# A change to a kernel

A Trainium2 kernel in Tile for eight cores. Each change is traced through the code before it is run; then its result is given, and at the end why.

## The inputs

From the reference program:

~~~python
D_MODEL = 1024
BATCH = 1
SEQ = 512
DEPTH = 2
CHUNK = 64
HEAD_DIM = 64
A_HEADS = 8
A_LEFT_CHUNKS = 8
A_BAND = (A_LEFT_CHUNKS + 1) * CHUNK
REL_CLIP = 128
A_WIDTH = A_HEADS * HEAD_DIM
B_HEADS = 8
B_KV_HEADS = 2
B_WINDOW = 128
B_LEFT_CHUNKS = B_WINDOW // CHUNK - 1
B_BAND = (B_LEFT_CHUNKS + 1) * CHUNK
B_WIDTH = B_HEADS * HEAD_DIM
B_KV_WIDTH = B_KV_HEADS * HEAD_DIM
N_BRANCHES = 2
IN_COLS = 3 * A_WIDTH + B_WIDTH + 2 * B_KV_WIDTH + N_BRANCHES * D_MODEL
D_FF = 2816
N_EXPERTS = 8
TOP_K = 2
D_FF_EXPERT = 1408
N_DENSE = (DEPTH + 1) // 2
N_MOE = DEPTH // 2
EPS = 1e-6
NEG_INF = -1e30
kernel_name = "hybrid_chunk_relpos_swa_sink_moe"
_drawn_inputs = setup_float32
def setup_float32(seed: int = 0) -> dict:
    key = jax.random.key(0)
    ks = jax.random.split(key, 20)
    def nrm(k, shape, scale):
        return jax.random.normal(k, shape, jnp.float32) * scale
    return {
        "x": nrm(ks[0], (BATCH, SEQ, D_MODEL), 1.0),
        "norm_mix": 1.0 + nrm(ks[1], (DEPTH, D_MODEL), 0.05),
        "w_in": nrm(ks[2], (DEPTH, D_MODEL, IN_COLS), D_MODEL ** -0.5),
        "b_gate": nrm(ks[3], (DEPTH, N_BRANCHES * D_MODEL), 0.1),
        "rel_bias": nrm(ks[4], (DEPTH, A_HEADS, 2 * REL_CLIP + 1), 0.1),
        "sinks": nrm(ks[5], (DEPTH, B_HEADS), 0.5),
        "w_branch_a": nrm(ks[6], (DEPTH, A_WIDTH, D_MODEL), A_WIDTH ** -0.5),
        "w_branch_b": nrm(ks[7], (DEPTH, B_WIDTH, D_MODEL), B_WIDTH ** -0.5),
        "w_out": nrm(ks[8], (DEPTH, D_MODEL, D_MODEL), D_MODEL ** -0.5),
        "norm_ffn": 1.0 + nrm(ks[9], (DEPTH, D_MODEL), 0.05),
        "ffn_w_gate": nrm(ks[10], (N_DENSE, D_MODEL, D_FF), D_MODEL ** -0.5),
        "ffn_w_up": nrm(ks[11], (N_DENSE, D_MODEL, D_FF), D_MODEL ** -0.5),
        "ffn_w_down": nrm(ks[12], (N_DENSE, D_FF, D_MODEL), D_FF ** -0.5),
        "w_router": nrm(ks[13], (N_MOE, D_MODEL, N_EXPERTS), D_MODEL ** -0.5),
        "moe_w_gate": nrm(ks[14], (N_MOE, N_EXPERTS, D_MODEL, D_FF_EXPERT), D_MODEL ** -0.5),
        "moe_w_up": nrm(ks[15], (N_MOE, N_EXPERTS, D_MODEL, D_FF_EXPERT), D_MODEL ** -0.5),
        "moe_w_down": nrm(ks[16], (N_MOE, N_EXPERTS, D_FF_EXPERT, D_MODEL), D_FF_EXPERT ** -0.5),
        "norm_final": 1.0 + nrm(ks[17], (D_MODEL,), 0.05),
    }
def setup_float32(seed=0):
    import zlib
    import numpy as np
    out = dict(_drawn_inputs(seed))
    spreads = {}
    factors = {'b_gate': 3.989, 'rel_bias': 2.921, 'sinks': 3.804}
    for name, (base, spread) in spreads.items():
        noise = np.random.default_rng([zlib.crc32(name.encode()), seed]).standard_normal(out[name].shape)
        drawn = base * np.exp(spread * noise) if base else spread * noise
        out[name] = __import__('jax').numpy.asarray(drawn.astype(out[name].dtype))
    for name, factor in factors.items():
        out[name] = (out[name] * factor).astype(out[name].dtype)
    return out
def setup_inputs():
    return {k: jnp.asarray(v).astype(jnp.bfloat16) for k, v in setup_float32(0).items()}
~~~

## The kernel

This version passes the check below. Lines that stand in the diff are not repeated here, as marked.

~~~python
from concourse import mybir, bass
from concourse.masks import make_identity
from concourse.kernels.custom_comms.mesh import tile_mesh_allgather_device, tile_mesh_alltoall_device
BF = mybir.dt.bfloat16
F16 = mybir.dt.float16
F32 = mybir.dt.float32
ACT = mybir.ActivationFunctionType
OP = mybir.AluOpType
AX = mybir.AxisListType
G = [list(range(8))]
W8 = ("core_a", "core_b", "hbm")
C = 160
EPS = 1e-6
NEG = -1e30
def input_shard_spec():
    return {
        "x": (None, W8, None),
        "rel_bias": (None, W8, None),
        "sinks": (None, W8),
        "ffn_w_gate": (None, None, W8),
        "ffn_w_up": (None, None, W8),
        "ffn_w_down": (None, W8, None),
        "moe_w_gate": (None, W8, None, None),
        "moe_w_up": (None, W8, None, None),
        "moe_w_down": (None, W8, None, None),
    }
def kernel(tc, ins, outs):
    nc = tc.nc
    pe, dve, act, pool, sp = nc.tensor, nc.vector, nc.scalar, nc.gpsimd, nc.sync
    with tc.sbuf_pool(name="wts", bufs=1) as wp, tc.sbuf_pool(name="cst", bufs=1) as cp, \
            tc.sbuf_pool(name="wrk", bufs=1) as sb, tc.psum_pool(name="ps", bufs=8) as pp, \
# ... lines 32 to 40 stand in the diff
        act.dma_start(out=gstg[32:40], in_=ins["norm_final"].rearrange("(k p) -> k p", p=128))
        sp.dma_start(out=gstg[40:44], in_=ins["b_gate"].rearrange("l (b r) -> (l b) r", b=2)[:, bass.ds(pid * 128, 128)])
        wqk, wv, wgt, wab, wo = [], [], [], [], []
        NOSYNC = mybir.DependencyInfo(mybir.DependencyClass.NoSync, mybir.DependencyReason.DATA)
        SYNC = mybir.DependencyInfo(mybir.DependencyClass.Sync, mybir.DependencyReason.DATA)
        hist = []
# ... lines 47 to 54 stand in the diff
                tc.add_manual_dep(d.ins, anchor[0].ins.name, SYNC, reason="window")
                anchor[0] = None
            hist.append(d)
        def load_qkv(l):
            wqk.append(wp.tile([128, 8, 256], BF, name=f"wqk{l}", tag="wqk"))
            wv.append(wp.tile([128, 8, 128], BF, name=f"wv{l}", tag="wv"))
            win = ins["w_in"][l].rearrange("(k p) c -> p k c", p=128)
            for t, c0, src in (
                (wqk[l], 0, pid * 64), (wqk[l], 64, pid * 64 + 1536),
                (wqk[l], 128, pid * 64 + 512), (wqk[l], 192, (pid // 4) * 64 + 2048),
                (wv[l], 0, pid * 64 + 1024), (wv[l], 64, (pid // 4) * 64 + 2176),
            ):
                ld(t[:, :, c0:c0 + 64], win[:, :, bass.ds(src, 64)])
        def load_g(l):
            wgt.append(wp.tile([128, 8, 256], BF, name=f"wgt{l}", tag="wgt"))
            win = ins["w_in"][l].rearrange("(k p) c -> p k c", p=128)
            for b in range(2):
                for h in range(2):
                    ld(wgt[l][:, 4 * h:4 * h + 4, b * 128:(b + 1) * 128], win[:, 4 * h:4 * h + 4, bass.ds(pid * 128 + (2304 + b * 1024), 128)])
        def load_ab(l):
            wab.append(wp.tile([128, 8, 1024], BF, name=f"wab{l}", tag="wab"))
# ... lines 76 to 103 stand in the diff
            for f in range(0, 11, 2):
# ... lines 105 to 131 stand in the diff
        for l in range(2):
            dve.tensor_copy(extt[:, l, 257:384], rbt[:, l, 256:257].to_broadcast([1, 127]))
            dve.tensor_copy(crow[:, l], rbt[:, l, 256:257].to_broadcast([1, 128]))
        act.dma_start(out=ext[:].rearrange("l c -> (l c)").unsqueeze(0), in_=extt[:].rearrange("o l c -> o (l c)"))
        dT = cp.tile([128, 2, 256], BF, name="dT")
        with nc.allow_non_contiguous_dma(reason="toeplitz"):
            e = ext[:]
            src = bass.AP(tensor=e.tensor, offset=e.offset + 1, ap=[[1, 128], [384, 2], [1, 256]])
            act.dma_start(out=dT[:], in_=src)
        for l in range(2):
            dve.memset(dT[0:64, l, 0:64], NEG)
# ... lines 143 to 149 stand in the diff
        slope = cp.tile([128, 1], F32, name="slope")
        pidv = dve.partition_id()
        dve.tensor_copy(slope[:], sl8[:, bass.ds(pidv, 1)])
        bB = []
        for l in range(2):
            t = cp.tile([128, 193], BF, name=f"bB{l}")
            dve.tensor_scalar(t[:, 0:192], it2[:], slope[:], None, OP.mult)
            dve.memset(t[0:64, 128:192], NEG)
# ... lines 158 to 164 stand in the diff
        pool.iota(iop[:], [[1, 128]], base=0, channel_multiplier=-1, allow_small_or_imprecise_dtypes=True)
        ltri = cp.tile([128, 128], BF, name="ltri")
        dve.tensor_scalar(ltri[:], iop[:], 0.0, None, OP.is_gt)
        iof = cp.tile([128, 128], F32, name="iof")
        pool.iota(iof[:], [[1, 128]], base=-127, channel_multiplier=1, allow_small_or_imprecise_dtypes=True)
        jdb = cp.tile([128, 128], BF, name="jdb")
# ... lines 171 to 238 stand in the diff
                     (1, 3): (3, 0), (1, 0): (3, 193), (1, 2): (4, 0), (1, 1): (4, 193)}
            seen = set()
            def bias_mm(bk, c0, n, lhsT, rhs):
# ... lines 242 to 280 stand in the diff
            act.activation(qT[:], qps[:], ACT.Copy, scale=0.125)
            dve.tensor_copy(kT[:], kps[:])
            act.copy(vT[:], vps_[:])
            for hd, i in order:
                bk, c0, n, nn, k0 = SB[(hd, i)]
                p0 = 64 * hd
                pe.matmul(bk[:, c0:c0 + n], qT[p0:p0 + 64, 128 * i:128 * i + 128], kT[p0:p0 + 64, k0:k0 + n], start=False, stop=True, skip_group_check=True)
            v = sb.tile([128, 4, 128], F16, name="v")
            vps = psum((128, 4, 128), F16)
            for t in range(4):
# ... lines 291 to 311 stand in the diff
                dve.tensor_reduce(nmx[:], bk[:, c0:c0 + nn], AX.X, OP.max, negate=True)
                P = sb.tile([128, 512], F16, name="P", bufs=4)
                sm = sb.tile([128, 1], F32, name="sm", bufs=8)
                e = act.activation(P[:, 0:nn], bk[:, c0:c0 + nn], ACT.Exp, bias=nmx[:], accum_out=sm[:])
# ... lines 316 to 322 stand in the diff
                pt = psum()
                PT = sb.tile([128, 512], F16, name="PT", bufs=3)
                blocks = []
                if hd == 1 and i > 0:
                    pe.matmul(pt[64:128, 0:128], P[:, 0:64], dg[:], start=True, stop=True, skip_group_check=True)
                    pe.matmul(pt[:, 128:256], P[:, 64:192], dg[:], start=True, stop=True, skip_group_check=True)
                    if eng is act:
                        act.copy(PT[64:128, 0:128], pt[64:128, 0:128])
                        act.copy(PT[:, 128:256], pt[:, 128:256])
                    else:
                        dve.tensor_copy(PT[64:128, 0:128], pt[64:128, 0:128])
                        dve.tensor_copy(PT[:, 128:256], pt[:, 128:256])
                    blocks = [(i - 1, 64, 0), (i, 0, 128)]
                else:
                    for j in range(n // 128):
                        pe.matmul(pt[:, j * 128:(j + 1) * 128], P[:, j * 128:(j + 1) * 128], dg[:], start=True, stop=True, skip_group_check=True)
                        blocks.append((j, 0, j * 128))
                    if eng is act:
                        act.copy(PT[:, 0:n], pt[:, 0:n])
                    else:
                        dve.tensor_copy(PT[:, 0:n], pt[:, 0:n])
                return PT, blocks
            def pv(hd, i, PT, blocks):
                p0 = 64 * hd
                for x_, (vt, r0, c) in enumerate(blocks):
# ... lines 348 to 379 stand in the diff
                dve.scalar_tensor_tensor(t1[:], gg[:, 4 * c:4 * c + 4, 1], 1.0, psb[:], OP.add, OP.mult)
# ... lines 381 to 394 stand in the diff
                    for k in range(4):
                        for j in range(4):
                            pe.matmul(po[jh][:, j], wo[l][:, 4 * c + k, (4 * jh + j) * 128:(4 * jh + j + 1) * 128], mT[c][:, k],
                                      start=(c == 0 and k == 0 and j == 0), stop=(c == 1 and k == 3), skip_group_check=True)
            xn = []
            for c in range(2):
# ... lines 401 to 466 stand in the diff
        i8 = sb.tile([64, 8], mybir.dt.uint32, name="i8")
        dve.max_with_indices(m8[:], i8[:], lg[:])
# ... lines 469 to 480 stand in the diff
        dve.tensor_scalar(cb2[:], ite[:], i8f[:, 1:2], w2[:, 1:2], OP.is_equal, OP.mult)
        cb = sb.tile([64, 8], F32, name="cb")
# ... lines 483 to 488 stand in the diff
        msh = sb.tile([128, 4], BF, name="msh")
        dve.memset(msh[:, 0:1], 0.0)
        dve.tensor_copy(msh[:, 1:2], mk[:, 0:1])
        dve.tensor_tensor(msh[:, 2:3], msh[:, 1:2], mk[:, 1:2], OP.add)
        dve.tensor_tensor(msh[:, 3:4], msh[:, 2:3], mk[:, 2:3], OP.add)
        pps = psum((128, 4))
        pe.matmul(pps[:], ltri[:], mk[:], start=True, stop=False)
        pe.matmul(pps[:], ones[:], msh[:], start=False, stop=True)
        posm = sb.tile([128, 4], F32, name="posm")
        dve.scalar_tensor_tensor(posm[:], mk[:], -1000.0, pps[:], OP.mult, OP.add)
        S = sb.tile([128, 4, 256], F16, name="S")
# ... lines 500 to 505 stand in the diff
            for k in range(k0, k0 + kn):
                for a in range(4):
                    m = pe.matmul(ps[:, k - k0], hG[k // 4][:, a, (k % 4) * 128:(k % 4 + 1) * 128], S[:, a, 0:C], start=(a == 0), stop=(a == 3))
                    first = first or m
            if k0 % 4 == 0:
                dve.tensor_copy(hg[:, k0:k0 + kn], ps[:])
# ... lines 512 to 517 stand in the diff
            dve.tensor_scalar(dgw[:, a], idh[:], cwv[:, a:a + 1], None, OP.mult)
        STw = sb.tile([128, 2, 512], F16, name="STw")
        for s in range(2):
            ps = psum()
# ... lines 522 to 528 stand in the diff
            for b, w in ((0, mg), (1, mu)):
# ... lines 530 to 537 stand in the diff
            for f in range(11):
                pe.matmul(ps[:], aM[:, f, 0:128], md[:, f, h * 512:(h + 1) * 512], start=(f == 0), stop=(f == 10))
            if h == 0:
                dve.tensor_copy(ys[:, 0:512], ps[:])
            else:
                act.copy(ys[:, 512:1024], ps[:])
        ys2 = sb.tile([128, 512], F16, name="ys2")
        ps4 = [psum() for _ in range(4)]
        for f2 in range(6):
            for h in range(2):
                for fp in range(2):
                    f = 2 * f2 + fp
                    if f < 11:
                        g = 2 * h + fp
                        pe.matmul(ps4[g][32 * g:32 * g + 32], aM[:, f, 128:160], md[:, f, h * 512:(h + 1) * 512], start=(f < 2), stop=(f >= 9), skip_group_check=True)
        for g in range(4):
            if g % 2:
                dve.tensor_copy(ys2[32 * g:32 * g + 32], ps4[g][32 * g:32 * g + 32])
            else:
                act.copy(ys2[32 * g:32 * g + 32], ps4[g][32 * g:32 * g + 32])
        def partm(j, ps):
            h = j // 4
# ... lines 560 to 573 stand in the diff
            sp.dma_start(out=ov[h], in_=og[64 * h:64 * h + 64])
~~~

## The check

Each version is built for the chip and then run in the instruction-level simulator with its race detector on. The run must end, and the outputs must be finite and agree with the reference within bounds. A version can fail by a data race, a semaphore race, a deadlock, NaN or inf, wrong values, a read of memory that it has not written, or a refusal by the build. The simulator fills memory that was never written with NaN and refuses most reads of bytes that still belong to an earlier tile. Tile gives a tile its slot at its first write; tiles of one tag take their slots in the order in which the code first writes them, while other ready work may be reordered; a deadlock over slots is found when the kernel is built.

## Change 1, to the kernel above

~~~diff
--- before.py
+++ after.py
@@ -32,9 +32,11 @@
             tc.tile_pool(name="dr", bufs=1, space=bass.MemoryType.DRAM) as dp:
         def psum(shape=(128, 512), dt=F32):
             return pp.tile(list(shape), dt, name="ps", tag="ps")
+        LNEXP = "natural_log_exp_and_others"
+        pid = sp.partition_id()
         xs = cp.tile([64, 1024], BF, name="xs")
-        sp.dma_start(out=xs[:], in_=ins["x"][0])
-        pid = sp.partition_id()
+        act.dma_start(out=xs[:], in_=ins["x"][0])
+        act.preload_act_table_set(LNEXP)
         gstg = cp.tile([44, 128], BF, name="gstg")
         act.dma_start(out=gstg[0:16], in_=ins["norm_mix"].rearrange("l (k p) -> (l k) p", p=128))
         act.dma_start(out=gstg[16:32], in_=ins["norm_ffn"].rearrange("l (k p) -> (l k) p", p=128))
@@ -47,8 +49,8 @@
         anchor = [None]
         def ld(out, in_):
             d = sp.dma_start(out=out, in_=in_)
-            if len(hist) >= 2:
-                tc.add_manual_dep(d.ins, hist[-2].ins.name, SYNC, reason="pace")
+            if len(hist) >= 3:
+                tc.add_manual_dep(d.ins, hist[-3].ins.name, SYNC, reason="pace")
             if hist:
                 tc.add_manual_dep(d.ins, hist[-1].ins.name, NOSYNC, reason="order")
             if anchor[0] is not None:
@@ -76,28 +78,30 @@
             for h in range(4):
                 for b, n in ((0, "w_branch_a"), (1, "w_branch_b")):
                     ld(wab[l][64 * b:64 * b + 64, 2 * h:2 * h + 2], ins[n][l].rearrange("(r p) d -> p r d", p=64)[:, 2 * h:2 * h + 2])
-        def load_o(l):
-            wo.append(wp.tile([128, 8, 1024], BF, name=f"wo{l}", tag="wo"))
-            for h in range(4):
-                ld(wo[l][:, 2 * h:2 * h + 2], ins["w_out"][l].rearrange("(k p) d -> p k d", p=128)[:, 2 * h:2 * h + 2])
-        def load_ffn():
-            ffw = wp.tile([128, 11 * 1024], BF, name="ffw", tag="ffmd")
-            fg = ffw[:, 0:2816].rearrange("p (k c) -> p k c", k=8)
-            fu = ffw[:, 2816:5632].rearrange("p (k c) -> p k c", k=8)
-            fd = ffw[:, 5632:8704].rearrange("p (k c) -> p k c", k=3)
+        def load_o(l, hs):
+            if len(wo) <= l:
+                wo.append(wp.tile([128, 8, 1024], BF, name=f"wo{l}", tag="wo"))
+            for h in hs:
+                ld(wo[l][:, h:h + 1], ins["w_out"][l].rearrange("(k p) d -> p k d", p=128)[:, h:h + 1])
+        ffw = wp.tile([128, 11 * 1024], BF, name="ffw", tag="ffmd")
+        fg = ffw[:, 0:2816].rearrange("p (k c) -> p k c", k=8)
+        fu = ffw[:, 2816:5632].rearrange("p (k c) -> p k c", k=8)
+        fd = ffw[:, 5632:8704].rearrange("p (k c) -> p k c", k=3)
+        def load_fgu():
             for h in range(2):
                 for t, n in ((fg, "ffn_w_gate"), (fu, "ffn_w_up")):
                     ld(t[:, 4 * h:4 * h + 4], ins[n][0].rearrange("(k p) c -> p k c", p=128)[:, 4 * h:4 * h + 4])
-            ld(fd[:, 0:2], ins["ffn_w_down"][0, 0:256].rearrange("(f p) d -> p f d", p=128))
+        def load_fd():
+            ld(fd[:, 0:1], ins["ffn_w_down"][0, 0:128].rearrange("(f p) d -> p f d", p=128))
+            ld(fd[:, 1:2], ins["ffn_w_down"][0, 128:256].rearrange("(f p) d -> p f d", p=128))
             ld(fd[0:96, 2], ins["ffn_w_down"][0, 256:352])
-            return fg, fu, fd
-        moew = {}
+        mg = wp.tile([128, 8, 1408], BF, name="mg")
+        mu = wp.tile([128, 8, 1408], BF, name="mu")
         def load_gu(ch):
-            for n, t in (("moe_w_gate", "mg"), ("moe_w_up", "mu")):
-                if t not in moew:
-                    moew[t] = wp.tile([128, 8, 1408], BF, name=t)
+            for n, t in (("moe_w_gate", mg), ("moe_w_up", mu)):
                 a, b = ((0, 256), (256, 512), (512, 768), (768, 1024), (1024, 1408))[ch]
-                ld(moew[t][:, :, a:b], ins[n][0, 0].rearrange("(k p) c -> p k c", p=128)[:, :, a:b])
+                for h in range(2):
+                    ld(t[:, 4 * h:4 * h + 4, a:b], ins[n][0, 0].rearrange("(k p) c -> p k c", p=128)[:, 4 * h:4 * h + 4, a:b])
         def load_md():
             md = wp.tile([128, 11, 1024], BF, name="md", tag="ffmd")
             mdv = ins["moe_w_down"][0, 0].rearrange("(k p) c -> p k c", p=128)
@@ -105,27 +109,93 @@
                 ld(md[:, f:f + 2], mdv[:, f:f + 2]) if f < 10 else ld(md[:, 10:11], mdv[:, 10:11])
             return md
         load_qkv(0)
+        idb = cp.tile([128, 128], BF, name="idb")
+        make_identity(nc, idb[:])
+        ones = cp.tile([128, 128], BF, name="ones")
+        dve.memset(ones[:], 1.0)
+        epst = cp.tile([128, 1], F32, name="epst")
+        dve.memset(epst[:], EPS)
+        wz = cp.tile([128, 512], BF, name="wz")
+        dve.memset(wz[:], 0.0)
+        def warm(n, cols=512):
+            if n:
+                ps = psum()
+                for _ in range(n):
+                    pe.matmul(ps[:, 0:cols], ones[:], wz[:, 0:cols], start=True, stop=True, skip_group_check=True)
+        xT = [sb.tile([128, 4, 64], F32, name=f"xT{c}", bufs=2) for c in range(2)]
+        xps = psum((128, 8, 64), BF)
+        for k in range(8):
+            pe.transpose(xps[:, k], xs[:, k * 128:(k + 1) * 128], idb[0:64, 0:64])
+        for c in range(2):
+            dve.tensor_copy(xT[c][:], xps[:, 4 * c:4 * c + 4])
+        gps = psum((128, 44), BF)
+        pe.transpose(gps[:], gstg[:], idb[0:44, 0:44])
+        gn = cp.tile([128, 44], F32, name="gn")
+        dve.tensor_copy(gn[:], gps[:])
+        bh = cp.tile([128, 4], F32, name="bh")
+        dve.tensor_scalar(bh[:], gps[:, 40:44], 0.5, None, OP.mult)
+        def rms(xh, gi, tok=False, w=(0, 0, 0)):
+            warm(w[0])
+            ps = psum((128, 64))
+            xg, sqs = [], []
+            for c in range(2):
+                sq = sb.tile([128, 4, 64], BF, name="sq", bufs=2)
+                act.activation(sq[:], xh[c][:], ACT.Square)
+                sqs.append(sq)
+                for k in range(4):
+                    pe.matmul(ps[:], ones[:], sq[:, k], start=(c == 0 and k == 0), stop=(c == 1 and k == 3))
+                warm(w[1 + c])
+            ln = sb.tile([128, 64], F32, name="ln")
+            act.activation(ln[:], ps[:], ACT.Ln, bias=epst[:], scale=1.0 / 1024)
+            rb = sb.tile([128, 64], F32, name="rb")
+            last = act.activation(rb[:], ln[:], ACT.Exp, scale=-0.5)
+            for c in range(2):
+                t = sb.tile([128, 4, 64], F32, name="xg", bufs=2)
+                dve.tensor_tensor(t[:], xh[c][:], gn[:, gi * 8 + 4 * c:gi * 8 + 4 * c + 4].unsqueeze(2).to_broadcast([128, 4, 64]), OP.mult)
+                xg.append(t)
+            hT = [sb.tile([128, 4, 64], F16, name="hT", bufs=2) for c in range(2)]
+            for c in range(4):
+                dve.tensor_tensor(hT[c // 2][:, 2 * (c % 2):2 * (c % 2) + 2], xg[c // 2][:, 2 * (c % 2):2 * (c % 2) + 2], rb[:].unsqueeze(1).to_broadcast([128, 2, 64]), OP.mult)
+            if not tok:
+                return hT, last
+            p1 = psum((64, 1))
+            for c in range(2):
+                for k in range(4):
+                    pe.matmul(p1[:], sqs[c][:, k], ones[:, 0:1], start=(c == 0 and k == 0), stop=(c == 1 and k == 3))
+            l1 = sb.tile([64, 1], F32, name="l1")
+            act.activation(l1[:], p1[:], ACT.Ln, bias=epst[0:64], scale=1.0 / 1024)
+            r1 = sb.tile([64, 1], F32, name="r1")
+            act.activation(r1[:], l1[:], ACT.Exp, scale=-0.5)
+            return hT, last, xg, r1
+        def xchg(pairs, pat, a2a=False, sizes=None):
+            with tc.collective(replica_groups=G, shared_outs=[p[0] for p in pairs], sems=len(pairs)) as cc:
+                for i, p in enumerate(pairs):
+                    d, s_ = p[0], p[1]
+                    kw = {"rearrange" if a2a else "repeat": pat}
+                    inc = cc.remote_dma_broadcast_einops(d, s_, remote_sem=cc.sems[i], sizes=sizes, **kw)
+                    cc.wait_inc(cc.sems[i], inc, acquire=[d])
+        def gather_h(hT):
+            hAt = sb.tile([128, 4, 8, 2, 64], F16, name="hA")
+            hA = [hAt[:, c] for c in range(4)]
+            xchg([(hA[c].rearrange("p r k t -> p r (k t)"), hT[c // 2][:, 2 * (c % 2):2 * (c % 2) + 2].rearrange("p k t -> p (k t)")) for c in range(4)], "R p f -> S p R f")
+            return hA
+        def r8(ap):
+            return ap.rearrange("p (r t) -> p r t", r=8)
+        def table(name, after):
+            pl = act.preload_act_table_set(name)
+            tc.add_manual_dep(pl.ins, after.ins.name, NOSYNC, reason="table")
+        hT, e_ = rms(xT, 0)
+        table("exp_and_others", e_)
+        hA0 = gather_h(hT)
         rbt = cp.tile([1, 2, 257], BF, name="rbt")
         act.dma_start(out=rbt[:], in_=ins["rel_bias"].rearrange("l o c -> o l c"))
         ext = dp.tile([2, 384], BF, name="ext")
         snk = cp.tile([128, 2], BF, name="snk")
         act.dma_start(out=snk[:], in_=ins["sinks"].rearrange("l o -> o l").to_broadcast([128, 2]))
-        wr = cp.tile([128, 8, 8], BF, name="wr")
-        act.dma_start(out=wr[:], in_=ins["w_router"][0].rearrange("(k p) e -> p k e", p=128))
-        idb = cp.tile([128, 128], BF, name="idb")
-        make_identity(nc, idb[:])
         idh = cp.tile([128, 128], F16, name="idh")
         dve.tensor_copy(idh[:], idb[:])
-        idf = cp.tile([64, 64], F32, name="idf")
-        dve.tensor_copy(idf[:], idb[0:64, 0:64])
-        onf = cp.tile([64, 128], F32, name="onf")
-        dve.memset(onf[:], 1.0)
-        ones = cp.tile([128, 128], BF, name="ones")
-        dve.memset(ones[:], 1.0)
         onesr = cp.tile([1, 256], BF, name="onesr")
         dve.memset(onesr[:], 1.0)
-        mhalf = cp.tile([64, 1], F32, name="mhalf")
-        dve.memset(mhalf[:], -0.5)
         crow = cp.tile([1, 2, 128], BF, name="crow")
         extt = cp.tile([1, 2, 384], BF, name="extt")
         dve.tensor_copy(extt[:, :, 0:257], rbt[:])
@@ -143,7 +213,8 @@
         it = cp.tile([128, 192], F32, name="it")
         pool.iota(it[:], [[-1, 192]], base=64, channel_multiplier=1, allow_small_or_imprecise_dtypes=True)
         it2 = cp.tile([128, 192], F32, name="it2")
-        act.activation(it2[:], it[:], ACT.Abs)
+        dve.tensor_scalar(it2[:], it[:], -1.0, None, OP.mult)
+        dve.tensor_tensor(it2[:], it2[:], it[:], OP.max)
         sl8 = cp.tile([128, 8], F32, name="sl8")
         for h in range(8):
             dve.memset(sl8[:, h:h + 1], -(2.0 ** -(h + 1)))
@@ -158,7 +229,7 @@
             dve.memset(t[64:128, 0:64], NEG)
             dve.tensor_copy(t[:, 192:193], snk[:, l:l + 1])
             bB.append(t)
-        itc = cp.tile([128, 256], F32, name="itc")
+        itc = cp.tile([128, 256], F16, name="itc")
         pool.iota(itc[:, 0:128], [[1, 128]], base=-1000, channel_multiplier=0, allow_small_or_imprecise_dtypes=True)
         pool.iota(itc[:, 128:256].rearrange("p (g c) -> p g c", g=4), [[0, 4], [1, 32]], base=-872, channel_multiplier=0, allow_small_or_imprecise_dtypes=True)
         iop = cp.tile([128, 128], F32, name="iop")
@@ -171,68 +242,7 @@
         dve.tensor_scalar(jdb[:], iof[:], 0.0, None, OP.is_equal)
         ite = cp.tile([64, 8], F32, name="ite")
         pool.iota(ite[:], [[1, 8]], base=0, channel_multiplier=0, allow_small_or_imprecise_dtypes=True)
-        wr32 = cp.tile([128, 8, 8], F32, name="wr32")
-        dve.tensor_copy(wr32[:], wr[:])
-        gps = psum((128, 44), BF)
-        pe.transpose(gps[:], gstg[:], idb[0:44, 0:44])
-        gn = cp.tile([128, 44], F32, name="gn")
-        dve.tensor_copy(gn[:], gps[:])
-        bh = cp.tile([128, 4], F32, name="bh")
-        dve.tensor_scalar(bh[:], gps[:, 40:44], 0.5, None, OP.mult)
-        xT = [sb.tile([128, 4, 64], F32, name=f"xT{c}", bufs=2) for c in range(2)]
-        xps = psum((128, 8, 64), BF)
-        for k in range(8):
-            pe.transpose(xps[:, k], xs[:, k * 128:(k + 1) * 128], idb[0:64, 0:64])
-        for c in range(2):
-            dve.tensor_copy(xT[c][:], xps[:, 4 * c:4 * c + 4])
-        def rms(xh, gi, f32=False):
-            ps = psum((64, 1))
-            xg = []
-            for c in range(2):
-                sq = sb.tile([128, 4, 64], BF, name="sq", bufs=2)
-                act.activation(sq[:], xh[c][:], ACT.Square)
-                for k in range(4):
-                    pe.matmul(ps[:], sq[:, k], ones[:, 0:1], start=(c == 0 and k == 0), stop=(c == 1 and k == 3))
-            ms = sb.tile([64, 1], F32, name="ms")
-            dve.tensor_scalar(ms[:], ps[:], 1.0 / 1024, EPS, OP.mult, OP.add)
-            for c in range(2):
-                t = sb.tile([128, 4, 64], F32, name="xg", bufs=2)
-                dve.tensor_tensor(t[:], xh[c][:], gn[:, gi * 8 + 4 * c:gi * 8 + 4 * c + 4].unsqueeze(2).to_broadcast([128, 4, 64]), OP.mult)
-                xg.append(t)
-            rstd = sb.tile([64, 1], F32, name="rstd")
-            pool.tensor_tensor(rstd[:], ms[:], mhalf[:], OP.pow)
-            dgr = sb.tile([64, 64], F32, name="dgr")
-            dve.tensor_scalar(dgr[:], idf[:], rstd[:], None, OP.mult)
-            rps = psum((128, 64))
-            pe.matmul(rps[:], onf[:], dgr[:], start=True, stop=True)
-            rb = rps[:].unsqueeze(1).to_broadcast([128, 4, 64])
-            hT, h32 = [], []
-            for c in range(2):
-                h = sb.tile([128, 4, 64], F16, name="hT", bufs=2)
-                dve.tensor_tensor(h[:], xg[c][:], rb, OP.mult)
-                hT.append(h)
-            if not f32:
-                return hT
-            for c in range(2):
-                h = sb.tile([128, 4, 64], F32, name="h32", bufs=2)
-                dve.tensor_tensor(h[:], xg[c][:], rb, OP.mult)
-                h32.append(h)
-            return hT, h32
-        def xchg(pairs, pat, a2a=False, sizes=None):
-            with tc.collective(replica_groups=G, shared_outs=[d for d, _ in pairs], sems=len(pairs)) as cc:
-                for i, (d, s_) in enumerate(pairs):
-                    kw = {"rearrange": pat} if a2a else {"repeat": pat}
-                    inc = cc.remote_dma_broadcast_einops(d, s_, remote_sem=cc.sems[i], sizes=sizes, **kw)
-                    cc.wait_inc(cc.sems[i], inc, acquire=[d])
-        def gather_h(hT):
-            hA = [sb.tile([128, 8, 4, 64], F16, name=f"hA{c}") for c in range(2)]
-            xchg([(hA[c][:].rearrange("p r k t -> p r (k t)"), hT[c][:].rearrange("p k t -> p (k t)")) for c in range(2)], "R p f -> S p R f")
-            return hA
-        def r8(ap):
-            return ap.rearrange("p (r t) -> p r t", r=8)
-        def mixer(l, xT):
-            hT = rms(xT, l)
-            hA = gather_h(hT)
+        def mixer(l, xT, hA):
             SB = {}
             bank = [psum() for _ in range(5)]
             place = {(0, 3): (0, 0), (0, 2): (1, 0), (0, 0): (1, 384), (0, 1): (2, 0),
@@ -242,39 +252,35 @@
                 pe.matmul(bank[bk][:, c0:c0 + n], lhsT, rhs, start=bk not in seen, stop=False, skip_group_check=True)
                 seen.add(bk)
             order = [(0, 3), (1, 3), (0, 2), (1, 2), (0, 1), (1, 1), (0, 0), (1, 0)]
-            for hd, i in order:
-                bk, c0 = place[(hd, i)]
-                if hd == 0:
-                    n = 128 * (i + 1)
-                    if i >= 2:
-                        bias_mm(bk, c0, 128 * (i - 1), crow[:, l], onesr[:, 0:128 * (i - 1)])
-                    if i >= 1:
-                        bias_mm(bk, c0 + 128 * (i - 1), 128, dT[:, l, 128:256], jdb[:])
-                    bias_mm(bk, c0 + 128 * i, 128, dT[:, l, 0:128], jdb[:])
-                    SB[(hd, i)] = (bank[bk], c0, n, n, 0)
-                else:
-                    n = 128 if i == 0 else 192
-                    bias_mm(bk, c0, n + 1, idb[:], bB[l][:, 192 - n:193])
-                    SB[(hd, i)] = (bank[bk], c0, n, n + 1, 0 if i == 0 else 128 * i - 64)
+            def biases():
+                for hd, i in order:
+                    bk, c0 = place[(hd, i)]
+                    if hd == 0:
+                        n = 128 * (i + 1)
+                        if i >= 2:
+                            bias_mm(bk, c0, 128 * (i - 1), crow[:, l], onesr[:, 0:128 * (i - 1)])
+                        if i >= 1:
+                            bias_mm(bk, c0 + 128 * (i - 1), 128, dT[:, l, 128:256], jdb[:])
+                        bias_mm(bk, c0 + 128 * i, 128, dT[:, l, 0:128], jdb[:])
+                        SB[(hd, i)] = (bank[bk], c0, n, n, 0)
+                    else:
+                        n = 128 if i == 0 else 192
+                        bias_mm(bk, c0, n + 1, idb[:], bB[l][:, 192 - n:193])
+                        SB[(hd, i)] = (bank[bk], c0, n, n + 1, 0 if i == 0 else 128 * i - 64)
+            if l == 1:
+                biases()
             qps, kps, vps_ = psum(), psum(), psum()
-            first = None
-            for c in range(2):
+            for c in range(4):
                 for ps, w in ((qps, wqk[l][:, :, 0:128]), (kps, wqk[l][:, :, 128:256]), (vps_, wv[l][:, :, 0:128])):
-                    for k in range(4):
-                        m = pe.matmul(r8(ps[:]), w[:, 4 * c + k], hA[c][:, :, k], start=(c == 0 and k == 0), stop=(c == 1 and k == 3))
-                        if first is None:
-                            first = m
-            anchor[0] = first
+                    for k in range(2):
+                        m = pe.matmul(r8(ps[:]), w[:, 2 * c + k], hA[c][:, :, k], start=(c == 0 and k == 0), stop=(c == 3 and k == 1))
+                if c == 3:
+                    anchor[0] = m
+            load_g(l)
+            load_ab(l)
+            load_o(l, range(0, 4))
             if l == 0:
-                load_g(0)
-                load_ab(0)
-                load_o(0)
-            else:
-                load_g(1)
-                load_ab(1)
-                load_o(1)
-                load_gu(0)
-                load_gu(1)
+                biases()
             qT = sb.tile([128, 512], F16, name="qT")
             kT = sb.tile([128, 512], F16, name="kT")
             vT = sb.tile([128, 512], F16, name="vT")
@@ -291,21 +297,18 @@
                 pe.transpose(vps[:, t], vT[:, t * 128:(t + 1) * 128], idh[:])
             act.copy(v[:], vps[:])
             gT = sb.tile([128, 8, 2, 64], F16, name="gT")
-            gps = []
-            for b in range(2):
-                ps = psum()
-                for c in range(2):
-                    for k in range(4):
-                        pe.matmul(r8(ps[:]), wgt[l][:, 4 * c + k, b * 128:(b + 1) * 128], hA[c][:, :, k], start=(c == 0 and k == 0), stop=(c == 1 and k == 3))
-                gps.append(ps)
             gg = sb.tile([128, 8, 2, 64], F16, name="gg")
-            def gate_out():
-                for b in range(2):
-                    act.activation(gT[:, :, b], r8(gps[b][:]), ACT.Tanh, bias=bh[:, 2 * l + b:2 * l + b + 1], scale=0.5)
-                xchg([(gg[:].rearrange("p r b t -> p r (b t)"), gT[:].rearrange("p r b t -> p r (b t)"))], "R P S F -> S P R F", a2a=True)
+            gps = [None, None]
+            def gate_mm(z):
+                b, c = z // 4, z % 4
+                if c == 0:
+                    gps[b] = psum()
+                for k in range(2):
+                    pe.matmul(r8(gps[b][:]), wgt[l][:, 2 * c + k, b * 128:(b + 1) * 128], hA[c][:, :, k], start=(c == 0 and k == 0), stop=(c == 3 and k == 1))
+            def gate_act(b):
+                return act.activation(gT[:, :, b], r8(gps[b][:]), ACT.Tanh, bias=bh[:, 2 * l + b:2 * l + b + 1], scale=0.5)
             yps = psum()
             y = sb.tile([128, 8, 64], F16, name="y")
-            PTs = {}
             def soft(hd, i):
                 bk, c0, n, nn, k0 = SB[(hd, i)]
                 nmx = sb.tile([128, 1], F32, name="nmx", bufs=8)
@@ -316,7 +319,7 @@
                 rs = sb.tile([128, 1], F32, name="rs", bufs=8)
                 dve.reciprocal(rs[:], sm[:])
                 dg = sb.tile([128, 128], F16, name="dg", bufs=4)
-                dve.tensor_scalar(dg[:], idh[:], rs[:], None, OP.mult)
+                pool.tensor_scalar(dg[:], idh[:], rs[:], None, OP.mult)
                 return P, dg, e
             def trans(hd, i, P, dg, eng):
                 bk, c0, n, nn, k0 = SB[(hd, i)]
@@ -348,32 +351,37 @@
                     pe.matmul(yps[p0:p0 + 64, 128 * i:128 * i + 128], v[r0:128, vt, p0:p0 + 64], PT[r0:128, c:c + 128],
                               start=(x_ == 0), stop=(x_ == len(blocks) - 1), skip_group_check=True)
                 if hd == 1:
-                    dve.tensor_copy(y[:, 2 * i:2 * i + 2].rearrange("p s t -> p (s t)"), yps[:, 128 * i:128 * i + 128])
+                    return dve.tensor_copy(y[:, 2 * i:2 * i + 2].rearrange("p s t -> p (s t)"), yps[:, 128 * i:128 * i + 128])
             st, tr = {}, {}
-            last = None
             for z in range(len(order) + 2):
                 if z < len(order):
                     st[z] = soft(*order[z])
-                    last = st[z][2]
-                if z == 3:
-                    gate_out()
+                    gate_mm(z)
+                if z == 5:
+                    gate_act(0)
                 if 1 <= z <= len(order):
                     tr[z - 1] = trans(*order[z - 1], st[z - 1][0], st[z - 1][1], act if (z % 2) else dve)
+                if z == 8:
+                    g_ = gate_act(1)
                 if z >= 2:
-                    pv(*order[z - 2], *tr[z - 2])
-            pl = act.preload_act_table(ACT.Silu)
-            tc.add_manual_dep(pl.ins, last.ins.name, NOSYNC, reason="table")
+                    yl = pv(*order[z - 2], *tr[z - 2])
+            table(LNEXP, g_)
             yg = sb.tile([128, 8, 64], F16, name="yg")
-            xchg([(yg[:], y[:])], "R P S F -> S P R F", a2a=True)
+            xchg([(yg[:], y[:]), (gg[:].rearrange("p r b t -> p r (b t)"), gT[:].rearrange("p r b t -> p r (b t)"))], "R P S F -> S P R F", a2a=True)
+            anchor[0] = yl
+            load_o(l, range(4, 8))
+            if l == 0:
+                load_fgu()
+            else:
+                load_gu(2)
+                load_gu(3)
             mT = []
-            first = None
             for c in range(2):
                 psa, psb = psum((128, 4, 64)), psum((128, 4, 64))
                 for j in range(4):
                     for r in range(8):
                         for b, ps in ((0, psa), (1, psb)):
-                            m = pe.matmul(ps[:, j], wab[l][64 * b:64 * b + 64, r, (4 * c + j) * 128:(4 * c + j + 1) * 128], yg[64 * b:64 * b + 64, r], start=(r == 0), stop=(r == 7))
-                            first = first or m
+                            pe.matmul(ps[:, j], wab[l][64 * b:64 * b + 64, r, (4 * c + j) * 128:(4 * c + j + 1) * 128], yg[64 * b:64 * b + 64, r], start=(r == 0), stop=(r == 7))
                 t0 = sb.tile([128, 4, 64], F32, name="t0", bufs=2)
                 t1 = sb.tile([128, 4, 64], F32, name="t1", bufs=2)
                 dve.scalar_tensor_tensor(t0[:], gg[:, 4 * c:4 * c + 4, 0], 1.0, psa[:], OP.add, OP.mult)
@@ -381,14 +389,6 @@
                 m_ = sb.tile([128, 4, 64], F16, name="mT", bufs=2)
                 dve.tensor_tensor(m_[:], t0[:], t1[:], OP.add)
                 mT.append(m_)
-            anchor[0] = first
-            ret = None
-            if l == 0:
-                ret = load_ffn()
-            else:
-                load_gu(2)
-                load_gu(3)
-                load_gu(4)
             po = [psum((128, 4, 64)) for _ in range(2)]
             for c in range(2):
                 for jh in range(2):
@@ -401,66 +401,69 @@
                 x_ = sb.tile([128, 4, 64], F32, name=f"xT{c}", bufs=2)
                 dve.scalar_tensor_tensor(x_[:], po[c][:], 0.5, xT[c][:], OP.mult, OP.add)
                 xn.append(x_)
-            return xn, ret
+            return xn
+        CH = ((0, 4), (4, 2), (6, 2))
         def scatter_sum(part, xT):
-            snd = [sb.tile([128, 8, 4, 64], F16, name=f"snd{c}") for c in range(2)]
-            rc = [sb.tile([128, 8, 256], F16, name=f"rc{c}") for c in range(2)]
-            for j in range(8):
-                ps = psum()
-                part(j, ps)
-                dst, srcp = snd[j // 4][:, :, j % 4], ps[:].rearrange("p (s t) -> p s t", s=8)
-                if j % 2 == 0:
-                    act.copy(dst, srcp)
-                else:
-                    dve.tensor_copy(dst, srcp)
-            xchg([(rc[c][:], snd[c][:].rearrange("p s j t -> p s (j t)")) for c in range(2)], "R P S F -> S P R F", a2a=True)
-            xn = []
-            for c in range(2):
-                ps = psum((128, 4, 64))
+            snd = [sb.tile([128, 8, n, 64], F16, name=f"snd{c}") for c, (j0, n) in enumerate(CH)]
+            rc = [sb.tile([128, 8, n * 64], F16, name=f"rc{c}") for c, (j0, n) in enumerate(CH)]
+            for c, (j0, n) in enumerate(CH):
+                for j in range(j0, j0 + n):
+                    ps = psum()
+                    part(j, ps)
+                    dst, srcp = snd[c][:, :, j - j0], ps[:].rearrange("p (s t) -> p s t", s=8)
+                    if j % 2 == 0:
+                        act.copy(dst, srcp)
+                    else:
+                        dve.tensor_copy(dst, srcp)
+            xchg([(rc[c][:], snd[c][:].rearrange("p s j t -> p s (j t)")) for c in range(len(CH))], "R P S F -> S P R F", a2a=True)
+            xn = [sb.tile([128, 4, 64], F32, name=f"xT{c}", bufs=2) for c in range(2)]
+            for c, (j0, n) in enumerate(CH):
+                ps = psum((128, n, 64))
                 for r in range(8):
                     pe.matmul(ps[:].rearrange("p k t -> p (k t)"), idh[:], rc[c][:, r], start=(r == 0), stop=(r == 7))
-                x_ = sb.tile([128, 4, 64], F32, name=f"xT{c}", bufs=2)
-                dve.tensor_tensor(x_[:], ps[:], xT[c][:], OP.add)
-                xn.append(x_)
+                a = j0 % 4
+                dve.tensor_tensor(xn[j0 // 4][:, a:a + n], ps[:], xT[j0 // 4][:, a:a + n], OP.add)
             return xn
-        xT, (fg, fu, fd) = mixer(0, xT)
-        hT = rms(xT, 2)
+        xT = mixer(0, xT, hA0)
+        wr = cp.tile([128, 8, 8], BF, name="wr")
+        ld(wr[:], ins["w_router"][0].rearrange("(k p) e -> p k e", p=128))
+        wr32 = cp.tile([128, 8, 8], F32, name="wr32")
+        hT, e_ = rms(xT, 2, w=(2, 2, 2))
+        table("silu_and_others", e_)
         hA = gather_h(hT)
+        warm(6)
         aT = sb.tile([128, 3, 512], F16, name="aT")
         FT = ((0, 128), (1, 128), (2, 96))
         pgu = {(f, b): psum() for f, m in FT for b in range(2)}
-        first = None
-        for c in range(2):
+        for c in range(4):
             for f, m in FT:
                 for b, w in ((0, fg), (1, fu)):
-                    for k in range(4):
-                        mm = pe.matmul(r8(pgu[f, b][0:m]), w[:, 4 * c + k, f * 128:f * 128 + m], hA[c][:, :, k], start=(c == 0 and k == 0), stop=(c == 1 and k == 3))
-                        first = first or mm
-        anchor[0] = first
+                    for k in range(2):
+                        mm = pe.matmul(r8(pgu[f, b][0:m]), w[:, 2 * c + k, f * 128:f * 128 + m], hA[c][:, :, k], start=(c == 0 and k == 0), stop=(c == 3 and k == 1))
+            if c == 2:
+                anchor[0] = mm
+        load_fd()
         load_qkv(1)
+        load_gu(0)
+        load_gu(1)
         for f, m in FT:
             sg = sb.tile([128, 512], F16, name="sg", bufs=2)
             a_ = act.activation(sg[0:m], pgu[f, 0][0:m], ACT.Silu)
             dve.tensor_tensor(aT[0:m, f], pgu[f, 1][0:m], sg[0:m], OP.mult)
-        pl = act.preload_act_table(ACT.Exp)
-        tc.add_manual_dep(pl.ins, a_.ins.name, NOSYNC, reason="table")
+        table(LNEXP, a_)
+        dve.tensor_copy(wr32[:], wr[:])
         def part(j, ps):
             for f, m in FT:
                 pe.matmul(ps[:], fd[0:m, f, j * 128:(j + 1) * 128], aT[0:m, f], start=(f == 0), stop=(f == 2))
         xT = scatter_sum(part, xT)
-        xT, _ = mixer(1, xT)
-        hT, h32 = rms(xT, 3, f32=True)
-        htk = [sb.tile([64, 512], F16, name=f"htk{c}") for c in range(2)]
-        for c in range(2):
-            hps = psum((64, 512), F16)
-            for k in range(4):
-                pe.transpose(hps[:, k * 128:(k + 1) * 128], hT[c][:, k], idh[:])
-            act.copy(htk[c][:], hps[:])
-        hG = [sb.tile([128, 4, 512], F16, name=f"hA{c}") for c in range(2)]
-        xchg([(hG[c][:], htk[c][:]) for c in range(2)], "R (a b) f -> S (R b) a f", sizes={"b": 16, "a": 4})
+        hT, e_ = rms(xT, 1, w=(0, 2, 2))
+        table("exp_and_others", e_)
+        hA = gather_h(hT)
+        xT = mixer(1, xT, hA)
+        hT, e_, xg, r1 = rms(xT, 3, tok=True, w=(2, 2, 0))
         lps = psum((64, 8))
         for k in range(8):
-            pe.matmul(lps[:], h32[k // 4][:, k % 4], wr32[:, k], start=(k == 0), stop=(k == 7))
+            pe.matmul(lps[:], xg[k // 4][:, k % 4], wr32[:, k], start=(k == 0), stop=(k == 7))
         lg = sb.tile([64, 8], F32, name="lg")
         dve.tensor_copy(lg[:], lps[:])
         m8 = sb.tile([64, 8], F32, name="m8")
@@ -469,12 +472,15 @@
         i8f = sb.tile([64, 8], F32, name="i8f")
         dve.tensor_copy(i8f[:], i8[:])
         df = sb.tile([64, 1], F32, name="df")
-        dve.tensor_tensor(df[:], m8[:, 0:1], m8[:, 1:2], OP.subtract)
-        th = sb.tile([64, 1], F32, name="th")
-        act.activation(th[:], df[:], ACT.Tanh, scale=0.5)
+        dve.tensor_tensor(df[:], m8[:, 1:2], m8[:, 0:1], OP.subtract)
         w2 = sb.tile([64, 2], F32, name="w2")
-        dve.tensor_scalar(w2[:, 0:1], th[:], 0.5, 0.5, OP.mult, OP.add)
-        dve.tensor_scalar(w2[:, 1:2], th[:], -0.5, 0.5, OP.mult, OP.add)
+        ex = sb.tile([64, 1], F32, name="ex")
+        e_ = act.activation(ex[:], df[:], ACT.Exp, scale=r1[:])
+        table("silu_and_others", e_)
+        den = sb.tile([64, 1], F32, name="den")
+        dve.tensor_scalar(den[:], ex[:], 1.0, None, OP.add)
+        dve.reciprocal(w2[:, 0:1], den[:])
+        dve.tensor_tensor(w2[:, 1:2], ex[:], w2[:, 0:1], OP.mult)
         cb1 = sb.tile([64, 8], F32, name="cb1")
         dve.tensor_scalar(cb1[:], ite[:], i8f[:, 0:1], w2[:, 0:1], OP.is_equal, OP.mult)
         cb2 = sb.tile([64, 8], F32, name="cb2")
@@ -483,6 +489,17 @@
         dve.tensor_tensor(cb[:], cb1[:], cb2[:], OP.add)
         cw = sb.tile([128, 4, 1], F32, name="cw")
         xchg([(cw[:], cb[:].unsqueeze(2))], "R (a b) S f -> S (R b) a f", a2a=True, sizes={"b": 16, "a": 4})
+        htk = [sb.tile([64, 512], F16, name=f"htk{c}") for c in range(2)]
+        for c in range(2):
+            hps = psum((64, 512), F16)
+            for k in range(4):
+                pe.transpose(hps[:, k * 128:(k + 1) * 128], hT[c][:, k], idh[:])
+            if c:
+                act.copy(htk[c][:], hps[:])
+            else:
+                dve.tensor_copy(htk[c][:], hps[:])
+        hG = [sb.tile([128, 4, 512], F16, name=f"hG{c}", tag=("rc0", "snd0")[c]) for c in range(2)]
+        xchg([(hG[c][:], htk[c][:]) for c in range(2)], "R (a b) f -> S (R b) a f", sizes={"b": 16, "a": 4})
         mk = sb.tile([128, 4], BF, name="mk")
         cwv = cw[:].rearrange("p a o -> p (a o)")
         dve.tensor_scalar(mk[:], cwv, 0.0, None, OP.is_gt)
@@ -500,6 +517,7 @@
         for a in range(4):
             dve.tensor_scalar(S[:, a], itc[:], posm[:, a:a + 1], None, OP.is_equal)
         hg = sb.tile([128, 8, C], F16, name="hg")
+        warm(8)
         first = None
         for k0, kn in ((0, 2), (2, 2), (4, 2), (6, 2)):
             ps = psum((128, 2, C))
@@ -512,6 +530,7 @@
             else:
                 act.copy(hg[:, k0:k0 + kn], ps[:])
         anchor[0] = first
+        load_gu(4)
         md = load_md()
         dgw = sb.tile([128, 4, 128], F16, name="dgw")
         for a in range(4):
@@ -522,7 +541,6 @@
             for a in range(4):
                 pe.matmul(ps[:, a * 128:(a + 1) * 128], S[:, a, s * 128:s * 128 + 128], dgw[:, a], start=True, stop=True, skip_group_check=True)
             dve.tensor_copy(STw[:, s].rearrange("p (s a b) -> p a s b", a=4, b=16), ps[:].rearrange("p (a s b) -> p a s b", a=4, b=16))
-        mg, mu = moew["mg"], moew["mu"]
         aM = sb.tile([128, 11, C], F16, name="aM")
         for f in range(11):
             ps = psum((128, 2, C))
@@ -530,8 +548,9 @@
                 for k in range(8):
                     pe.matmul(ps[:, b], w[:, k, f * 128:(f + 1) * 128], hg[:, k], start=(k == 0), stop=(k == 7))
             sg = sb.tile([128, 512], F16, name="sg", bufs=2)
-            act.activation(sg[:, 0:C], ps[:, 0], ACT.Silu)
+            a_ = act.activation(sg[:, 0:C], ps[:, 0], ACT.Silu)
             dve.tensor_tensor(aM[:, f], ps[:, 1], sg[:, 0:C], OP.mult)
+        table(LNEXP, a_)
         ys = sb.tile([128, 1024], F16, name="ys")
         for h in range(2):
             ps = psum()
@@ -560,14 +579,14 @@
             pe.matmul(ps[:], ys[:, j * 128:(j + 1) * 128], STw[:, 0], start=True, stop=False)
             pe.matmul(ps[:], ys2[64 * h:64 * h + 64, (j % 4) * 128:(j % 4 + 1) * 128], STw[64 * h:64 * h + 64, 1], start=False, stop=True)
         xT = scatter_sum(partm, xT)
-        fT = rms(xT, 4)
+        fT, _ = rms(xT, 4, w=(0, 2, 2))
         ops = psum((128, 512), F32)
         for k in range(8):
             h = k // 4
             pe.matmul(ops[64 * h:64 * h + 64, (k % 4) * 128:(k % 4 + 1) * 128], fT[k // 4][:, k % 4], idh[:], start=True, stop=True, skip_group_check=True)
         fo = sb.tile([128, 512], BF, name="fo")
         dve.tensor_copy(fo[:], ops[:])
-        og = sb.tile([128, 8, 512], BF, name="og", tag="hA0")
+        og = sb.tile([128, 8, 512], BF, name="og", tag="hA")
         xchg([(og[:], fo[:])], "R p f -> S p R f")
         ov = outs[0][0].rearrange("(r t) (h f) -> h t r f", r=8, h=2)
         for h in range(2):
~~~

### Trace

**1. Hunks in the diff's order.**
- Head: `xs` load moves to the ACT queue, `pid` is read earlier, and a table set is preloaded.
- `ld`: pacing distance goes from 2 to 3.
- Loads: `load_o` takes a block list, `load_ffn` splits into `load_fgu` and `load_fd`, `load_gu` splits in halves, and `ffw`, `mg`, `mu` are made early.
- `rms`: rewritten with a ones matmul, Ln and Exp. `warm` is new. `hA` becomes one tile with four chunks.
- Constants: `wr` moves, `idf`, `onf`, `mhalf` go, `it2` is formed on DVE, and `itc` becomes F16.
- Mixer: biases come after q/k/v in layer 0, gate matmuls go inside the softmax loop, `dg` moves to Pool, and one two-pair exchange carries y and the gates.
- `scatter_sum`: three chunks of 4, 2 and 2.
- Router: works on unnormalised `xg`. `hG` uses tags `rc0` and `snd0`. `og` uses tag `hA`.

**2. Removed names.** `idf`, `onf`, `mhalf` and `dgr` served only the old `rms`; `h32` served only the old router matmul. `moew` is replaced by the tiles `mg` and `mu`. `wr` is made after mixer 0, filled by `ld(wr[:], ...)`, and read by `dve.tensor_copy(wr32[:], wr[:])` after that. `ones`, `epst`, `idb`, `gn` and `bh` are written before the first `rms`. No read precedes its writer.

**3. New `rms`.** `pe.matmul(ps[:], ones[:], sq[:, k], ...)` has K=128, M=128, N=64, giving the feature sum on every partition. Eight matmuls run, start at c=0,k=0 and stop at c=1,k=3. Ln of (sum/1024 + EPS), then Exp with scale -0.5, gives rstd. For c=0..3, `hT[c // 2][:, 2 * (c % 2):...]` covers blocks 0-1, 2-3, 4-5, 6-7. Both `sq` tiles are held for `p1` when `tok` is set, and `bufs=2` holds two. Each DVE op reads SBUF only. The values agree with the old formula.

**4. Does `warm` disturb an open sum?** Its tile is a separate slot, and each slot is a bank. The Trainium skill's PSUM page states that `first_mm` clears bits only in the bank it writes. The open `ps` group sits in another bank. The warm tile has no reader, so its slot frees after its own matmuls.

**5. Gather layout.** `hAt` is [128,4,8,2,64] F16, 8192 bytes. `hA[c]` is [128,8,2,64], and its source is the 128-element pair of blocks 2c and 2c+1. Consumers use `w[:, 2 * c + k]` with `hA[c][:, :, k]`: c=0 gives blocks 0,1 and c=3 gives 6,7. Four disjoint regions have four semaphores, each waited with `acquire=[d]`. `og` needs 8*512*2 = 8192 bytes, the same slot size, and is written after the last gate matmul of mixer 1.

**6. PSUM slots in the mixer: can they deadlock?** Layer 0 first writes q, k, v (3), then five banks: 8. Layer 1 writes five banks, then q, k, v: 8. The transposed `vps` takes a slot after `qps` is copied to `qT`. In the loop, `gps[0]` opens at z=0, `pt` at z=1, `yps` at z=2 and `gps[1]` at z=4. Bank 0 holds only (0,3), so it is free after z=0. At z=2 the live tiles are banks 1-4, `gps[0]` and `yps`, which is six, plus up to two `pt`. At z=4, `soft(0, 1)` ends bank 2, leaving three banks, two gates and `yps`: six again. `gate_act(0)` at z=5 frees one more. Each later need follows a release made by earlier code, so no cycle forms.

**7. Gate groups.** `gate_mm(z)` has b=z//4, c=z%4. z=0..3 completes `gps[0]`, read at z=5; z=4..7 completes `gps[1]`, read at z=8. Both parts of `gT` are written before the merged exchange. `g_` is set at z=8, and `yl` is last set at z=9 from order[7]=(1,0), whose hd==1 branch returns the copy.

**8. `pool.tensor_scalar(dg[:], idh[:], rs[:], ...)`.** All operands are in SBUF, so Pool's lack of PSUM access does not matter. `dg` is written by Pool and read by PE, which is a tracked tile dependency; `bufs=4` is unchanged.

**9. Load queue: can an anchor wait on a later load?** Order: qkv0; anchor last q/k/v matmul; g0, ab0, o0 blocks 0-3; anchor `yl`; o0 blocks 4-7, fgu, wr; anchor FFN c=2; fd, qkv1, gu0, gu1; anchor; g1, ab1, o1 blocks 0-3; `yl`; o1 blocks 4-7, gu2, gu3; anchor `first`; gu4, md. `yl` needs qkv and gates only. FFN c=2 needs fg and fu, loaded earlier, not fd. `first` needs `hG` and `S`. wqk1 and wo1 wait for layer 0 readers that are already done; md waits for `ffw`, last read in `part`. None points forward.

**10. `scatter_sum`.** Parts have n=4,2,2, `rc` rows of 256,128,128, and ps [128,n,64]. Writes land at xn[0][0:4], xn[1][0:2] and xn[1][2:4], so every element is written. `xT` keeps two generations in two slots.

**11. Shared tags.** `rc0` is 8*256*2 = 4096 bytes, `snd0` 8*4*64*2 = 4096, and `hG` 4*512*2 = 4096. First-write order on each tag is the FFN's tile, then `hG`, then the MoE tile. `hG` is read only by the `hg` matmuls, before `partm`. As `hG` is listed in `shared_outs`, its readiness goes through the same collective path as `rc`; the helper's inside is not printed.

**12. Router.** Logits lack the positive per-token rstd, so the top two are unchanged. `ex = exp(r1*(m2-m1))`, w0 = 1/(1+ex), w1 = ex*w0: the two-way softmax, with ex at most 1.

**13. `itc` in F16.** Values run from -1000 to -841, integers below 2048, so exact. Equality with `posm` still holds. `it2` becomes max(-it, it), the absolute value.

**14. Tables.** Softmax and tanh run under `exp_and_others`, which has both; Ln and Exp share one set. The skill's ScalarE page says a back-end pass puts a load before an activation that needs one, so a reordered preload costs time. Whether the builder's name `preload_act_table_set` takes these strings is not printed.

**15. Space.** `hA1` (4096 bytes), `h32`, `onf`, `idf` and half of `itc` go; `wz` (1024) and a few small tiles come. Use shrinks.

**16. Weighing.** No fault was followed to an end. The riskiest new access is `hG` landing remotely in the slots of `rc0` and `snd0`. It is closed by `shared_outs=[p[0] for p in pairs]` with `acquire=[d]`, and by first-write order within the tag. The forecast is that the version will pass, with residual doubt in the four-semaphore collective and the preload call.

Verdict before the run: it passes the check (chance of passing: 77 in 100).

### Result

The version passed the check.

## Why change 1 passed

A near version read memory that it had not written, or went out of bounds:

~~~text
concourse.bass_interp.WorkerFailure: Worker process crashed during simulation: 1 (exit code 1), 2 (exit code 1), 3 (exit code 1), 4 (exit code 1), 5 (exit code 1), 6 (exit code 1), 7 (exit code 1), 8 (exit code 1)
Worker 1 raised RuntimeError: Attempt to read data for sbuf tensor mg_119 (id: 9) accessed memory that's uninitialized
(The other workers' errors are in this exception's `raised`, and on stderr.)
~~~

From that version to this one:

~~~diff
--- before.py
+++ after.py
@@ -374,6 +374,6 @@
                 load_fgu()
             else:
+                load_gu(2)
                 load_gu(3)
-                load_gu(4)
             mT = []
             for c in range(2):
@@ -531,4 +531,5 @@
                 act.copy(hg[:, k0:k0 + kn], ps[:])
         anchor[0] = first
+        load_gu(4)
         md = load_md()
         dgw = sb.tile([128, 4, 128], F16, name="dgw")
~~~

The most fragile part is the re-ordered streaming of the expert weights. `mg` and `mu` are now created early and filled by separate `load_gu(ch)` calls spread over the kernel. The MoE loop `for f in range(11)` reads all 1408 columns, so each of the five ranges `(0, 256), (256, 512), (512, 768), (768, 1024), (1024, 1408)` needs a call written before that loop.

This version has all five. `load_gu(0)` and `load_gu(1)` follow `load_qkv(1)`; `load_gu(2)` and `load_gu(3)` run in the layer 1 mixer; `load_gu(4)` follows `anchor[0] = first`. Inside a call, the halves `4 * h:4 * h + 4` cover the eight row blocks.

The near version called 3 and 4 in the mixer and nothing for 2. Columns 512 to 767 of `mg`, which f = 4 and f = 5 read, had no writer. Tile orders a read after writes that exist; it adds no missing write. Hence "sbuf tensor mg_119 ... uninitialized". `mu` had the same gap, but the loop reads `mg` first. The line that closes it is `load_gu(2)`. Moving chunk 4 later is safe because it is still written ahead of its readers in the code. The rule, that unwritten bytes may as a rule not be read, comes from the check and the message.

The trace in hindsight. Step 9 came closest to the deciding point: it lists gu0, gu1, gu2, gu3 and gu4 once each, but asks only whether an anchor waits on a later load. It never matched the chunk ranges to the columns the MoE loop reads, and step 16 named `hG` as the riskiest access instead. Step 14 left open whether `preload_act_table_set` takes the set names, and step 11 rested on a helper whose inside is not printed. The pass settles that the builder accepts the names and that the simulator found no race over `hG`; it settles nothing about the chip.

To carry over. When one tile's load is split into numbered chunks called from different places, list the ranges of every call written before the first full read and check that they cover the tile.
